# A change to a kernel

A Trainium2 kernel in Tile. Each change is traced through the code before it is run; then its result is given, and at the end why.

## The inputs

From the reference program:

~~~python
D_MODEL = 1024
BATCH = 1
SEQ = 256
DEPTH = 1
D_CONV = D_MODEL // 2
D_POOL = D_MODEL // 2
D_SC = D_MODEL // 2
CONV_A_K = 31
SC_K = 3
POOL_WINDOWS = (2, 4, 8, 16)
N_POOL_GROUPS = len(POOL_WINDOWS)
POOL_GROUP_DIM = D_POOL // N_POOL_GROUPS
POOL_OUT_DIM = D_MODEL // N_POOL_GROUPS
MAX_WINDOW = max(POOL_WINDOWS)
N_BRANCH = 3
PROJ_SPLITS = (D_CONV, 2 * D_CONV, 2 * D_CONV + D_POOL, 2 * D_CONV + D_POOL + D_SC,
               2 * D_CONV + D_POOL + 2 * D_SC, 2 * D_CONV + D_POOL + 3 * D_SC)
D_IN_PROJ = 2 * D_CONV + D_POOL + 3 * D_SC + N_BRANCH * D_MODEL
N_MEM = 256
XATTN_HEADS = 4
XATTN_HEAD_DIM = D_MODEL // XATTN_HEADS
MOE_GROUPS = 4
EXPERTS_PER_GROUP = 4
N_EXPERTS = MOE_GROUPS * EXPERTS_PER_GROUP
EXPERT_TOP_K = 2
D_EXPERT = D_MODEL // 4
EPS = 1e-6
GRID_W = 64
ATT_HEADS = 8
ATT_KV_HEADS = 2
ATT_HEAD_DIM = 64
ATT_Q_DIM = ATT_HEADS * ATT_HEAD_DIM
ATT_KV_DIM = ATT_KV_HEADS * ATT_HEAD_DIM
ATT_BLOCK = 128
ROPE_THETA = 10000.0
X_HEADS = 4
def setup_inputs(seed=0):
    out = dict(first_inputs(seed))
    for name, value in second_inputs(seed + 1).items():
        if name != "x":
            out[name + "_2"] = value
    return out
def setup_inputs(seed=0):
    import zlib
    import numpy as np
    out = dict(_drawn_inputs(seed))
    spreads = {}
    factors = {'pool_scale': 3.448,
     'norm_x_g': 8.0,
     'norm_mem_g': 3.503,
     'b_rg': 28.109,
     'b_re': 22.265,
     'q_norm_g_2': 8.0,
     'k_norm_g_2': 6.54,
     'conv_b_2': 3.912,
     'hg_lb_2': 2.778,
     'hg_out_norm_g_2': 3.006}
    for name, (base, spread) in spreads.items():
        noise = np.random.default_rng([zlib.crc32(name.encode()), seed]).standard_normal(out[name].shape)
        drawn = base * np.exp(spread * noise) if base else spread * noise
        out[name] = jnp.asarray(drawn.astype(out[name].dtype))
    for name, factor in factors.items():
        out[name] = (out[name] * factor).astype(out[name].dtype)
    return out
~~~

## The kernel

This version passes the check below. Parts that the changes do not touch are left out, as marked.

~~~python
import copy
from contextlib import ExitStack, contextmanager
import numpy as np
import concourse.bacc as bacc
import concourse.bass as bass
import concourse.tile as tile
from concourse import mybir
from concourse.bass_utils import run_bass_kernel_spmd
F32 = mybir.dt.float32
F32R = mybir.dt.float32r
U8 = mybir.dt.uint8
AF = mybir.ActivationFunctionType
# ... lines 13 to 16 left out
T = 256
D = 1024
EPS = 1e-6
# ... lines 20 to 25 left out
def weight_plan():
    plan = []
    def lin(name, groups, nk, rows=None):
        rows = np.arange(nk * P) if rows is None else rows
        for cols in groups:
            for k in range(0, nk, 2):
                plan.append((name, None, rows[k * P:(k + 2) * P], cols))
# ... lines 33 to 42 left out
    for cols in quads(0, 2):
        plan.append(("w_pool_grp", None, np.arange(P), cols))
# ... lines 45 to 52 left out
    def gate_up(e):
        for k in range(0, 8, 2):
            plan.append(("w_e_gu", e, np.arange(k * P, (k + 2) * P), np.arange(512)))
    gate_up(0)
    for e in range(16):
        if e < 15:
            gate_up(e + 1)
        for k in range(2):
            plan.append(("w_e_down", e, np.arange(k * P, (k + 1) * P), np.arange(1024)))
# ... lines 62 to 66 left out
    plan.append(("w_in_2", None, np.arange(1024), np.arange(3200, 3328)))
# ... lines 68 to 76 left out
    for i in range(0, 22, 2):
        if i < 18:
            up(i + 4)
        for k in range(i, i + 2):
            plan.append(("w_down_2", None, np.arange(k * P, (k + 1) * P), np.arange(1024)))
# ... lines 82 to 88 left out
VOFF = {}
# ... lines 90 to 111 left out
class Task:
    def __init__(self, gen, prio, ready):
        self.gen, self.prio, self.ready = gen, prio, ready
        self.pe, self.on, self.done, self.busy = False, None, False, False
    def at(self):
        t = 0.0 if self.on is None else self.on()
        return None if t is None or self.busy else max(self.ready, t)
# ... lines 119 to 123 left out
class Clock:
# ... lines 125 to 142 left out
    def issue(self, eng, cost, reads, writes, lag=0.0):
# ... lines 144 to 146 left out
        for ap in writes:
            name, lo, hi = self.span(ap)
            l = [e for e in self.log.get(name, ()) if not (lo <= e[0] and e[1] <= hi)]
            l.append([lo, hi, end, True, eng])
            self.log[name] = l
        for ap in reads:
# ... lines 153 to 158 left out
            else:
                l.append([lo, hi, end, False, eng])
# ... lines 161 to 190 left out
class Net:
# ... lines 192 to 196 left out
    def __init__(self, ctx, tc, aps, dbg=None):
# ... lines 198 to 201 left out
        self.S = Engine(self.c, tc.nc.scalar, "act")
# ... lines 203 to 205 left out
        self.stg = pool("stg", self.STG)
        self.wsp = pool("wsp", 4)
        self.big = pool("big", 8)
        self.sml = pool("sml", 3)
        self.pg = pool("pg", 4, space=PSUM)
# ... lines 211 to 214 left out
        self.live, self.held = [], {}
        self.pieces, off = [], 0
        for name, _, rows, cols in PLAN:
            nk, nc_ = len(rows) // P, len(cols)
            self.pieces.append((name, nk, nc_, off))
# ... lines 220 to 226 left out
    def tile(self, pool, shape, dt, tag, bufs):
# ... lines 228 to 233 left out
        ring.append(name)
# ... lines 235 to 252 left out
    def t1(self, w=256):
        return self.tile(self.sml, [P, 256], F32, "t1", 4)[:, :w]
    def t2(self, tag="t2", bufs=2, pool=None):
        return self.tile(pool or self.sml, [P, 2, T], F32, tag, bufs)
    def col(self, w, tag="col", bufs=8):
        return self.tile(self.sml, [P, 16 if tag == "col" else 8], F32, tag, bufs)[:, :w]
    def row(self, tag, bufs=1, pool=None):
        return self.tile(pool or self.sml, [P, T], F32, tag, bufs)
    def vec(self, name, i, n=1):
        o, _ = VOFF[name]
# ... lines 263 to 269 left out
    def spawn(self, gen, prio):
        t = Task(gen, prio, self.now)
        self.tasks.append(t)
        self.tasks.sort(key=lambda x: x.prio)
        return t
    def step(self, t):
        t.ready = t.at()
        t.busy, self.c.last = True, 0.0
        try:
            w = next(t.gen)
            t.pe, t.on = w is not None and w[0] == "pe", w[1] if w is not None else None
# ... lines 281 to 285 left out
    def runnable(self, t, late=False):
        at = t.at()
        if at is None or t.pe:
            return at is not None and at <= self.now
# ... lines 290 to 313 left out
    def split_weight(self, eng, n, src):
# ... lines 315 to 320 left out
        else:
# ... lines 322 to 327 left out
            if n in self.lent:
                view = self.lent.pop(n)
                if self.lending:
                    self.spare.append(view)
            self.load()
    def cost(self, n):
        name, nk, nc, _ = self.pieces[n]
        return nk * nc / 1024 * (1.3 if name.startswith("w_e") else 2.7)
    def load(self, most=1 << 30):
        while self.n_dma < min(len(self.pieces), most):
            _, nk, nc, off = self.pieces[self.n_dma]
            w = nk * nc
            if len(self.ringed) < self.STG:
                s = self.tile(self.stg, [P, 1024], F32, "stg", self.STG)[:, :w]
# ... lines 342 to 350 left out
    def lend(self, n):
        self.lending = True
        for _ in range(n):
# ... lines 354 to 361 left out
    def advance(self, goal=None):
        if goal is not None and self.runnable(goal, True):
# ... lines 364 to 368 left out
        if t is not None:
# ... lines 370 to 375 left out
    def need(self, t, until=None):
        while t is not None and not t.done and not (until and until()):
# ... lines 378 to 380 left out
            at = [x.at() - (0 if x.pe else self.AHEAD) for x in self.tasks if x.at() is not None]
# ... lines 382 to 384 left out
            else:
                x = next((x for x in [t] + self.tasks if x.at() is not None), None)
                if x is not None:
# ... lines 388 to 396 left out
    def bank(self, n=1):
# ... lines 398 to 404 left out
        bs = [self.bank_tile() for _ in range(n)]
        return bs[0] if n == 1 else bs
    def acquire(self, tag, n, most):
        yield None, lambda: 0.0 if self.held.get(tag, 0) + n <= most else None
        self.held[tag] = self.held.get(tag, 0) + n
    def bank_tile(self):
        b = self.tile(self.pm, [P, 512], F32, "m", 4)
        self.live.append(b.tensor.name)
# ... lines 413 to 417 left out
    def unbank(self, *bs):
        for b in bs:
            self.live.remove(b.tensor.name)
    def gtile(self):
        if len(self.gowner) >= 2:
            self.need(self.gowner[-2])
        self.gowner.append(None)
        return Group([self.gbank() for _ in range(2)])
    def gbank(self):
        return self.tile(self.pg, [P, 512], F32, "g", 4)
    def evac(self, gen, act=None, ks=(), prio=0):
        t = self.spawn(gen, prio)
        self.gowner[-1] = t
        if act is not None:
            for k in ks:
                act.dep[k] = t
        return t
    def take(self, name):
        nm, nk, ncol, _ = self.pieces[self.used]
        assert nm == name, (nm, name)
        while self.n_lo <= self.used:
            if not self.advance():
                self.force()
        hi, lo = self.whi.pop(self.used), self.wlo.pop(self.used)
        self.used += 1
        return [(hi[:, k * ncol:(k + 1) * ncol], lo[:, k * ncol:(k + 1) * ncol]) for k in range(nk)]
    def block(self, act, k):
        if not act.ok[k]:
            self.need(act.dep[k], lambda: act.ok[k])
    def settle(self, aps, out):
        at = self.c.when(aps, out)
        while at > self.now + 0.1 and self.advance():
            pass
    def mm(self, out, lhsT, rhs, start, stop):
        n = size(rhs)
        slow = rhs.dtype == F32
        self.c.issue("pe", 0.004 + n * (4 if slow else 1) / 2400.0, [lhsT, rhs], [out])
        self.nc.tensor.matmul(out, lhsT, rhs, start=start, stop=stop, skip_group_check=True)
    def transpose(self, out, in_, ident):
        self.c.issue("pe", 0.213, [in_], [out])
        self.nc.tensor.transpose(out, in_, ident)
    def lin(self, name, act, npc=4, nm=4):
        ps = self.gtile()
        nk, k = sum(self.pieces[self.used + i][1] for i in range(npc)), 0
        for _ in range(npc):
            for whi, wlo in self.take(name):
                self.block(act, k)
                self.settle((whi, wlo, act.hi[:, k], act.lo[:, k]), ps.flat)
                for m in range(nm):
                    ms = slice(m * P, (m + 1) * P)
                    self.mm(ps[:, m], whi[:, ms], act.hi[:, k], k == 0 and m % 2 == 0, False)
                    self.mm(ps[:, m], whi[:, ms], act.lo[:, k], False, False)
                    self.mm(ps[:, m], wlo[:, ms], act.hi[:, k], False, k == nk - 1)
                k += 1
                self.run()
        return ps
    def lin_tok(self, name, act, npc=4):
        ps = self.gtile()
        nk, k = sum(self.pieces[self.used + i][1] for i in range(npc)), 0
        for _ in range(npc):
            for whi, wlo in self.take(name):
                self.block(act, k)
                self.settle((whi, wlo, act.hi[:, k], act.lo[:, k]), ps.flat)
                w = whi.shape[1]
                for i in range(2):
                    o = ps.flat[i][:, :w]
                    tk = slice(i * P, (i + 1) * P)
                    self.mm(o, act.hi[:, k, tk], whi, k == 0, False)
                    self.mm(o, act.hi[:, k, tk], wlo, False, False)
                    self.mm(o, act.lo[:, k, tk], whi, False, k == nk - 1)
                k += 1
                self.run()
        return ps.flat
    def new_act(self, nk=8):
        if nk == 8:
            return Act(self.t8(F32R), self.t8(F32R), nk)
        if nk == 4:
            return Act(self.v4(F32R), self.v4(F32R), nk)
        p, tags = self.ph
        return Act(*[self.tile(p, [P, 2, T], F32R, "ea", 6) for _ in range(2)], nk)
    def split(self, act, k, n, src):
        self.S.copy(act.hi[:, k:k + n], src)
        self.V.tensor_sub(act.lo[:, k:k + n], src, act.hi[:, k:k + n])
        act.mark(k, n)
    def split_gain(self, act, x, gain, k):
        self.S.activation(act.hi[:, k], x[:, k], AF.Copy, scale=gain)
        self.V.scalar_tensor_tensor(act.lo[:, k], x[:, k], gain, act.hi[:, k], op0=ALU.mult, op1=ALU.subtract)
# ... lines 505 to 517 stand in the diff
        def add(self, x, gain=None, keep=None):
            net = self.net
            self.n += 1
            s = net.t2(*(keep, 2 if keep == "sq" else 1) if keep else ("sq", 2) if self.acc is not None else (self.tag, 1))
            if gain is None:
                net.S.activation(s, x, AF.Square)
            else:
                for i in range(2):
                    net.S.activation(s[:, i], x[:, i], AF.Square, scale=gain(i))
            if self.acc is None or keep:
                self.acc = self.acc or s
                self.tiles.append(s)
            else:
                net.V.tensor_add(self.acc, self.acc, s)
    def mean_bc(self, out, acc, ones, first=True, last=True):
        n = acc.shape[1]
        for i in range(n):
            self.mm(out, ones, acc[:, i], first and i == 0, last and i == n - 1)
    def mean_col(self, out, acc, first=False, last=True):
        for i in range(2):
            for j in range(2):
                self.mm(out[:, i:i + 1], acc[:, j, i * P:(i + 1) * P], self.ones1024[:, 0:1],
                        first and i == 0 and j == 0, last and j == 1)
    def rms(self, tiles, r, rc=None):
        b = yield from self.bank()
        for n, acc in enumerate(tiles):
            first, last = n == 0, n == len(tiles) - 1
            if n:
                yield "pe", lambda: self.c.when([acc])
            if r is not None:
                self.mean_bc(b[:, :T], acc, self.ones1024, first, last)
            if rc is not None:
                self.mean_col(b[:, T:T + 2], acc, first and r is None, last)
        yield
        if r is not None:
            self.rsqrt(r, b[:, :T], T)
        if rc is not None:
            self.rsqrt(rc, b[:, T:T + 2], 2)
        self.unbank(b)
    def memory(self, mem, gname, act, r=None, rc=None, first=None):
        m, st = self.t8(), self.Sum(self, "macc")
        def fetch(k, n):
            self.dma(self.nc.sync, m[:, k:k + n], mem[:, k:k + n])
        if first is None:
            fetch(0, 8)
        else:
            first(fetch)
        def parts():
            for k in range(8):
                if k % 2 == 0:
                    yield None, lambda: self.c.when([m[:, k:k + 2]])
                self.split_gain(act, m, self.vec(gname, k), k)
                if k % 2:
                    yield
            if r is not None:
                for k in range(0, 8, 2):
                    st.add(m[:, k:k + 2])
                    yield
        t = self.spawn(parts(), 2)
        act.dep = [t] * 8
        return (self.rms_task(st, t, None, rc, 2), self.rms_task(st, t, r, None, 6)) if r is not None else t
    def k_proj(self, name, act, g, kT, rt, r):
        ps = self.lin(name, act)
        def ev():
            yield from self.wait(rt)
            for j in range(2):
                self.V.tensor_mul(kT[:, 4 * g + 2 * j:4 * g + 2 * j + 2], ps[:, 2 * j:2 * j + 2], self.bc(r, 2))
                yield
        return self.evac(ev())
    def v_proj(self, name, act, g, v, rt, rc):
        ps = self.lin_tok(name, act)
        def ev():
            yield from self.wait(rt)
            for i in range(2):
                self.S.activation(v[:, i, g * 512:(g + 1) * 512], ps[i], AF.Copy, scale=rc[:, i:i + 1])
                yield
        return self.evac(ev())
    def softmax(self, ps, scale, nscale):
        nb, sm, rs = [self.col(2, "smx", 16) for _ in range(3)]
        self.V.tensor_reduce(nb, ps, axis=AX.X, op=ALU.max)
        self.V.tensor_mul(nb, nb, nscale)
        p = self.t2("prob", 4, self.ph[0])
        yield
        for i in range(2):
            self.S.activation(p[:, i], ps[:, i], AF.Exp, bias=nb[:, i:i + 1], scale=scale[:, i:i + 1],
# ... lines 603 to 608 left out
    def scales(self, rt, rc, by):
        sc = [self.col(2, "scl", 4) for _ in range(2)]
        def gen():
            yield from self.wait(rt)
            for t, b in zip(sc, (by, -by)):
                self.V.tensor_scalar(t, rc, b, None, op0=ALU.mult)
        return self.spawn(gen(), 0), sc
    def transpose_p(self, p):
# ... lines 617 to 621 left out
        pT = self.t2("probT", 2, self.ph[0])
# ... lines 623 to 626 left out
    def xhead(self, h, q, kT, v, out, deps, vdep, sc):
# ... lines 628 to 637 left out
        yield None, lambda: vdep[h // 2].ready if vdep[h // 2] is not None and vdep[h // 2].done else None
# ... lines 639 to 651 left out
    def xattn(self, name, act, rt, rc, kT, v, kdep, vdep, fill):
        out = self.new_act()
        self.warm(AF.Exp)
        sct, sc = self.scales(rt, rc, 1.0 / 16)
# ... lines 656 to 668 left out
    def consts(self):
# ... lines 670 to 673 left out
        self.eps = const("eps", 1, EPS)
        self.eps2 = const("eps2", 1, EPS * EPS)
# ... lines 676 to 714 left out
    def mixer(self, act, kproj):
        V, S = self.V, self.S
# ... lines 717 to 719 left out
        def a_ev(g, ps):
            s = self.t2("ev", 2)
# ... lines 722 to 725 left out
        for g in range(2):
            ps = self.lin(w, act)
            a_done.append(self.evac(a_ev(g, ps)))
# ... lines 729 to 734 left out
        def c_ev(g, ps):
            s = self.t2("ev", 2)
# ... lines 737 to 740 left out
        for g in range(2):
            ps = self.lin(w, act)
            c_done.append(self.evac(c_ev(g, ps)))
# ... lines 744 to 764 left out
        def gates(n=2):
# ... lines 766 to 770 left out
            for _ in range(n):
                ps = self.lin(w, act)
                sg = self.v4()
                out.append((sg, self.evac(ev(ps, sg))))
            return out
        g2 = gates()
        merged = [self.v4() for _ in range(2)]
# ... lines 778 to 812 left out
        def p_out(g, ps, dep):
            yield from self.wait(g1[g][1], dep)
            for s in self.PAIRS:
                t = self.t2()
# ... lines 817 to 823 left out
        for g in range(2):
            ps = self.gtile()
            (whi, wlo), = self.take("w_pool_grp")
            for m in range(4):
                ms, k = slice(m * P, (m + 1) * P), 2 * g + m // 2
                self.mm(ps[:, m], whi[:, ms], pact.hi[:, k], m % 2 == 0, False)
                self.mm(ps[:, m], whi[:, ms], pact.lo[:, k], False, False)
                self.mm(ps[:, m], wlo[:, ms], pact.hi[:, k], False, True)
# ... lines 832 to 836 left out
        def a_out(g, ps):
            yield from self.wait(g0[g][1], mdep[g])
            for j, s in enumerate(self.PAIRS):
                t = self.t2("ev", 2)
# ... lines 841 to 849 left out
    def conv_a(self, apad, done, aact):
        V, S = self.V, self.S
        acc = self.v4()
        for g in range(2):
            yield from self.wait(done[g])
            bs = (2 * g, 2 * g + 1)
            w = lambda b, j: self.vec("conv_a_w", b * 31 + j)
            for b in bs:
                S.activation(acc[:, b], apad[:, b, 0:T], AF.Identity, scale=w(b, 0), bias=self.vec("conv_a_b", b))
            yield
            for j in range(1, 31):
                for b in bs:
# ... lines 862 to 878 left out
        self.rsqrt(rl, var, T)
        self.unbank(b)
        yield
        for i in range(4):
            V.scalar_tensor_tensor(acc[:, i], acc[:, i], self.vec("ln_a_g", i), rl, op0=ALU.mult, op1=ALU.mult)
            S.activation(acc[:, i], acc[:, i], AF.Silu, bias=self.vec("ln_a_b", i))
# ... lines 885 to 888 left out
    def residual(self, name, act, gname):
# ... lines 890 to 905 left out
        for g in range(2):
            ps = self.lin(name, act)
            ts.append(self.evac(ev(g, ps), nxt, range(4 * g, 4 * g + 4)))
        return nxt, st, ts
    def rms_task(self, st, after, r, rc=None, prio=0):
        def gen():
            if after is not None:
                yield from self.wait(after)
                self.warm(AF.Abs_reciprocal_sqrt)
            yield from self.rms(st.tiles, r, rc)
        return self.spawn(gen(), prio)
    def pc(self, w):
        return self.col(2 * w, "rt", 24).rearrange("p (i e) -> p i e", i=2)
# ... lines 919 to 928 left out
    def route(self, rc, sel):
        V, S = self.V, self.S
# ... lines 931 to 935 left out
        l = self.t1(40).rearrange("p (i e) -> p i e", i=2)
        b4 = lambda t: t.to_broadcast([P, 2, 4])
        yield
        for i in range(2):
            V.scalar_tensor_tensor(l[:, i], lg[:, i], rc[:, i:i + 1], self.br, op0=ALU.mult, op1=ALU.add)
# ... lines 941 to 953 left out
        pr = self.t1(32).rearrange("p (i g e) -> p i g e", i=2, g=4)
# ... lines 955 to 979 left out
        _, oh2 = self.first_max(l2)
# ... lines 981 to 985 left out
        sv = self.col(16).rearrange("p (i e) -> p i e", i=2)
        V.tensor_copy(sv[:, :, 0:1], rc[:, :, None])
# ... lines 988 to 1006 left out
    def new_ea(self):
        return [self.tile(self.ph[0], [P, 2, P], F32R, "mea", 4) for _ in range(2)]
# ... lines 1009 to 1021 left out
    def overflow(self, xh, xl, loads):
        V, S = self.V, self.S
# ... lines 1024 to 1028 left out
        gt = lambda: Group([self.pg.tile([P, 512], F32, tag="g", name=self.name("g_")) for _ in range(2)])
# ... lines 1030 to 1038 left out
        for g in range(4):
# ... lines 1040 to 1055 left out
            for e in range(4):
# ... lines 1057 to 1063 left out
                for _ in self.expert_hidden(h, sc, e, ea):
# ... lines 1065 to 1087 left out
        self.S.activation(hi, ps, AF.Copy, scale=g)
        self.V.scalar_tensor_tensor(lo, ps, g, hi, op0=ALU.mult, op1=ALU.subtract)
    def moe(self, st, xdone, fill):
        V, S = self.V, self.S
        p = self.ph[0]
        rc = self.col(2, "rc", 2)
        rt = self.rms_task(st, xdone[1], None, rc)
        xh, xl = [self.t8(F32R).rearrange("p a t -> p (a t)").rearrange("p (i d) -> p i d", i=2) for _ in range(2)]
# ... lines 1096 to 1111 left out
        def routing():
            yield from self.wait(rt)
            yield from self.route(rc, sel)
# ... lines 1115 to 1120 left out
        of = lambda nm, e: [i for i, x in enumerate(PLAN) if x[:2] == (nm, e)]
# ... lines 1122 to 1133 left out
    def experts(self, xh, xl, sel, sc):
        V, S = self.V, self.S
# ... lines 1136 to 1164 left out
        dn = [self.bank_now().rearrange("p (a t) -> p a t", a=2) for _ in range(4)]
        def hidden(e):
# ... lines 1167 to 1169 left out
            for _ in range(4):
# ... lines 1171 to 1176 left out
        def combine(g, y, after):
# ... lines 1178 to 1183 left out
            for m in range(8):
                if m % 4 == 0:
                    yield "pe", lambda: 0.0 if after is None else after.ready if after.done else None
# ... lines 1187 to 1191 left out
        for e in range(16):
# ... lines 1193 to 1195 left out
            if e % 4 == 0:
                self.need(last)
                y = [self.gbank() for _ in range(2)]
# ... lines 1199 to 1209 left out
    def block1(self):
        x = self.x
        mem, rm, rmc = self.new_act(), self.row("rm"), self.col(2, "rmc", 1)
        def first(fetch):
            for i in range(4):
                self.load(i + 1)
                if i == 0:
                    self.dma(self.nc.sync, self.vecs, self.a["vecs"])
                fetch(2 * i, 2)
                if i:
                    ks = ((0, 4), (4, 6), (6, 8))[i - 1]
                    self.dma(self.nc.sync, x[:, ks[0]:ks[1]], self.a["xT"][:, ks[0]:ks[1]])
            self.load()
            self.dma(self.nc.sync, self.cst, self.a["cst"])
        mt = self.memory(self.a["memT"], "norm_mem_g", mem, rm, rmc, first)
        act, st, r = self.new_act(), self.Sum(self), self.row("r", 2)
        def squares():
            for k in range(0, 8, 2):
                yield None, lambda: self.c.when([x[:, k:k + 2]])
                st.add(x[:, k:k + 2])
                yield
        def start():
            yield from self.wait(rt)
            for k in range(0, 8, 2):
                h = self.t2()
                for i in range(2):
                    self.V.scalar_tensor_tensor(h[:, i], x[:, k + i], self.vec("norm_mix_g", k + i), r,
                                                op0=ALU.mult, op1=ALU.mult)
                self.split(act, k, 2, h)
                yield
        rt = self.rms_task(st, self.spawn(squares(), 1), r, None, 1)
        act.dep = [self.spawn(start(), 1)] * 8
        kT = self.t8()
        v = self.t8().rearrange("p a t -> p (a t)").rearrange("p (i d) -> p i d", i=2)
        vd = [self.v_proj("w_xkv", mem, 0, v, mt[0], rmc), None]
        kd = []
        def keys():
            self.spawn(self.late_consts(), 9)
            for g in range(2):
                kd.append(self.k_proj("w_xkv", mem, g, kT, mt[1], rm))
        with self.phase("mix", t4=8, pad=2, padw=286):
            mact = self.mixer(act, keys)
        act, st, xd = self.residual("w_o", mact, "norm_x_g")
        rc = self.col(2, "rc", 2)
        rt = self.rms_task(st, xd[1], None, rc)
        self.show("x1", x)
        def fill():
            vd[1] = self.v_proj("w_xkv", mem, 1, v, mt[0], rmc)
        with self.phase("xattn", t4=2):
            o = self.xattn("w_xq", act, rt, rc, kT, v, kd, vd, fill)
            self.drain(*o.dep)
        mem2 = self.new_act()
        self.rm2, self.rmc2 = self.row("rm"), self.col(2, "rmc", 1)
        self.mt2 = self.memory(self.a["memT_2"], "mem_norm_g_2", mem2, self.rm2, self.rmc2)
        _, st, xd = self.residual("w_xo", o, None)
        self.show("x2", x)
        self.kT2 = self.t8()
        def fill2():
            self.kd2 = [self.k_proj("w_xkv_2", mem2, g, self.kT2, self.mt2[1], self.rm2) for g in range(2)]
        with self.phase("moe"):
            dn = self.moe(st, xd, fill2)
        return dn
    def between(self, dn):
        V, x = self.V, self.x
        gg = self.cpool.tile([P, 8], F32, name="gg")
        V.tensor_mul(gg, self.vec("norm_f_g", 0, 8), self.vec("pre_mix_g_2", 0, 8))
        act = self.new_act()
        st, sg = self.Sum(self), self.Sum(self, "macc")
        r, rc, rf = self.row("r", 2), self.col(2, "rc", 2), self.row("rl")
        def first():
            for j in range(4):
                s = slice(2 * j, 2 * j + 2)
                V.tensor_add(x[:, s], x[:, s], dn[j])
                for k in (2 * j, 2 * j + 1):
                    self.split_gain(act, x, gg[:, k:k + 1], k)
                yield
            self.live = []
            for j in range(4):
                k = 2 * j
                st.add(x[:, k:k + 2])
                sg.add(x[:, k:k + 2], lambda i: self.vec("norm_f_g", k + i))
                yield
            self.warm(AF.Abs_reciprocal_sqrt)
# ... lines 1293 to 1316 stand in the diff
                V.scalar_tensor_tensor(x[:, k], x[:, k], self.vec("norm_f_g", k), rf, op0=ALU.mult, op1=ALU.mult)
                yield
        t = self.spawn(first(), 0)
        t2 = self.spawn(second(), 1)
        act.dep = [t] * 8
        self.xt = self.spawn(scale(), 8)
        return act, t, t2, r, rc
    def mixer2(self, act, rt, rct, r, rc):
        V, S = self.V, self.S
        flat = lambda t: t.rearrange("p a t -> p (a t)")
        lbv = self.vec("hg_lb_2", 0, 16).rearrange("p (d l b) -> p d l b", d=2, l=2)
        mx = self.col(8).rearrange("p (d b) -> p d b", d=2)
        e = self.col(16).rearrange("p (d l b) -> p d l b", d=2, l=2)
        lb = self.cpool.tile([P, 2, 4], F32, name="lb")
        lbm = self.cpool.tile([P, 2, 4], F32, name="lbm")
        def bounds():
            V.tensor_max(mx, lbv[:, :, 0], lbv[:, :, 1])
            for l in range(2):
                V.tensor_sub(e[:, :, l], lbv[:, :, l], mx)
            S.activation(e, e, AF.Exp)
            V.tensor_add(lb, e[:, :, 0], e[:, :, 1])
            V.reciprocal(lb, lb)
            V.tensor_mul(lb, lb, e[:, :, 0])
            V.tensor_scalar(lbm, lb, -1.0, 1.0, op0=ALU.mult, op1=ALU.add)
            yield
        bt = self.spawn(bounds(), 3)
        p = self.ph[0]
        w = "w_in_2"
        f, kk, qq = [self.t8().rearrange("p (d a) t -> p d a t", d=2) for _ in range(3)]
        q = self.v4()
        sg = self.v4()
        vt = p.tile([P, 2, 640], F32, name="vt")
        qa, ka = self.v4(), self.row("ka", 1, p)
        def f_ev(d, ps):
            yield from self.wait(rt, bt)
            for s in self.PAIRS:
                V.tensor_mul(f[:, d, s], ps[:, s], self.bc(r, 2))
                S.activation(f[:, d, s], f[:, d, s], AF.Sigmoid)
                yield
            for b in range(4):
                V.tensor_scalar(f[:, d, b], f[:, d, b], lbm[:, d, b:b + 1], lb[:, d, b:b + 1],
                                op0=ALU.mult, op1=ALU.add)
            yield
            S.activation(flat(kk[:, d]), flat(f[:, d]), AF.Identity, scale=-1.0, bias=1.0)
        fd = [self.evac(f_ev(d, self.lin(w, act))) for d in range(2)]
        def mul_r(dst, ps, fin=None):
            for s in self.PAIRS:
                V.tensor_mul(dst[:, s], ps[:, s], self.bc(r, 2))
                if fin is not None:
                    S.activation(dst[:, s], dst[:, s], fin)
                yield
        qd = self.evac(mul_r(q, self.lin(w, act), AF.Silu))
        deps = {"f": fd, "q": qd, "v": []}
        deps["hg"] = hg = self.spawn(self.hgrn(f, kk, qq, q, vt, sg, deps), 1)
        sqs = []
        def a_ev(ps):
            for s in self.PAIRS:
                S.copy(qa[:, s], ps[:, s])
                sq = self.t2("sq", 2)
                S.activation(sq, ps[:, s], AF.Square)
                sqs.append(sq)
                yield
        deps["a"] = self.evac(a_ev(self.lin(w, act)))
        def k_ev(ps):
            V.tensor_mul(ka, ps[:, 0], r)
            yield
            V.tensor_mul(sg[:, 0], ps[:, 1], r)
            V.tensor_mul(sg[:, 1:3], ps[:, 2:4], self.bc(r, 2))
        deps["k"] = self.evac(k_ev(self.lin(w, act)))
        heads = self.spawn(self.gqa(qa, ka, vt, deps, sqs, rct, rc), 2)
        def v_ev(g, ps):
            yield from self.wait(rct)
            for i in range(2):
                S.activation(vt[:, i, g * 320:(g + 1) * 320], ps[i][:, :320], AF.Copy, scale=rc[:, i:i + 1])
            yield
        for g in range(2):
            deps["v"].append(self.evac(v_ev(g, self.lin_tok(w, act))))
        def g_ev(ps):
            yield from self.wait(deps["k"])
            V.tensor_mul(sg[:, 3], ps[:, 0], r)
# ... lines 1397 to 1411 left out
    def gqa(self, qa, ka, vt, deps, sqs, rt, rc):
        V, S = self.V, self.S
        rq, rk = self.v4(), self.row("rk", 1, self.ph[0])[:, None]
        self.pairs, self.mact = [], None
        def pair(b):
            yield from self.acquire("prob", 2, 4)
            bs = yield from self.bank(2)
            sc = [x.rearrange("p (a t) -> p a t", a=2) for x in bs]
# ... lines 1420 to 1425 left out
            for j in range(2):
                p = yield from self.softmax(sc[j], *[t[:, :, b, j] for t in qs])
                probs.append(p)
                self.unbank(bs[j])
# ... lines 1430 to 1433 left out
            for j in range(2):
                pT = yield from self.transpose_p(probs[j])
                pTs.append(pT)
                yield
            self.held["prob"] -= 2
            yield None, lambda: None if self.mact is None else 0.0
# ... lines 1440 to 1454 left out
        ms = b[:, :16].rearrange("p (i b j) -> p i b j", i=2, b=4)
        for n in range(4):
            for i in range(2):
                self.mm(ms[:, i, n], sqs[n // 2][:, n % 2, i * P:(i + 1) * P], self.seg2, n == 0 and i == 0, True)
        yield
        qs = [self.col(16).rearrange("p (i b j) -> p i b j", i=2, b=4) for _ in range(2)]
        fl = [t.rearrange("p i b j -> p i (b j)") for t in qs]
        rb = rc[:, :, None].to_broadcast([P, 2, 8])
        m2, ri = self.t1(16), self.t1(16)
# ... lines 1464 to 1467 left out
        self.rsqrt(ri, m2, 16)
# ... lines 1469 to 1473 left out
        for n in range(0, 4, 2):
            x, y = qa[:, n:n + 2], rq[:, n:n + 2]
            sw = self.t2()
# ... lines 1477 to 1482 left out
        sq = self.t2("sq", 2)[:, 0]
# ... lines 1484 to 1487 left out
        rr = self.t1()
        self.rsqrt(rr, b[:, :T], T)
        self.unbank(b)
        V.scalar_tensor_tensor(ka, ka, self.vec("k_norm_g_2", 0), rr, op0=ALU.mult, op1=ALU.mult)
        sw = self.t1()
# ... lines 1493 to 1497 left out
    def hgrn(self, f, kk, qq, q, vt, sg, deps):
        V, S = self.V, self.S
# ... lines 1500 to 1504 left out
        at = self.t8().rearrange("p (i n) t -> p i n t", i=2)
# ... lines 1506 to 1538 left out
        for n_, h in enumerate(LEVELS):
# ... lines 1540 to 1546 left out
            for i in range(2):
                b = yield from prod(lambda n: xs[:, n * T + i * P:n * T + (i + 1) * P], lambda n: mixed(n, i, h))
                banks.append(b)
# ... lines 1550 to 1574 left out
        yield None, lambda: None if self.mact is None else 0.0
        mact = self.mact
        def tail(n):
# ... lines 1578 to 1584 left out
            sq, buf = self.t2("sq", 2), self.v4()
# ... lines 1586 to 1592 left out
            self.rsqrt(flat(rr), mb, 512)
# ... lines 1594 to 1598 left out
    def squared(self, st, y, banks, gname):
        V, S = self.V, self.S
        end = banks[-1][0] == 6
        if end:
            self.warm(AF.Abs_reciprocal_sqrt)
# ... lines 1604 to 1612 left out
    def lin_post(self, name, act, gname, gnext, fill=None, col=False):
# ... lines 1614 to 1617 left out
        return self.post(y, st, t, gnext, fill, col)
    def post(self, y, st, after, gnext, fill=None, col=False):
# ... lines 1620 to 1649 left out
        if col:
            rc = self.col(2, "rc", 2)
            return nxt, self.rms_task(sx, ft, None, rc), rc
        r2 = self.row("r", 2)
        return nxt, self.rms_task(sx, ft, r2), r2
    def down(self, dn, name, ea, first, last):
        def some(k, whi, wlo, blocks):
            for m in blocks:
                o, ms = dn[m // 2][:, m % 2], slice(m * P, (m + 1) * P)
                self.mm(o, whi[:, ms], ea.hi[:, k], first and k == 0 and m % 2 == 0, False)
                self.mm(o, whi[:, ms], ea.lo[:, k], False, False)
                self.mm(o, wlo[:, ms], ea.hi[:, k], False, last and k == 1)
# ... lines 1662 to 1673 left out
    def ffn(self, act, rt, r):
        V, S = self.V, self.S
        def hidden(i, ps, ea):
# ... lines 1677 to 1680 left out
            col = lambda m: (i + m) if m < 2 else 22 + i + m - 2
            for s in self.PAIRS:
                V.tensor_mul(u[:, s, 1:257], ps[:, s], self.bc(r, 2))
                for m in (s.start, s.start + 1):
                    S.activation(c[:, m], u[:, m, 0:T], AF.Identity, scale=self.vec("conv_w_2", col(m) * 3),
                                 bias=self.vec("conv_b_2", col(m)))
                yield
            for m in range(4):
                for j in (1, 2):
                    V.scalar_tensor_tensor(c[:, m], u[:, m, j:j + T], self.vec("conv_w_2", col(m) * 3 + j), c[:, m],
# ... lines 1691 to 1703 left out
        for i in range(0, 22, 2):
            if i < 18:
                ahead.append(group(i + 4))
            ea = ahead.pop(0)
            if dn is None:
                self.need(ea.dep[0])
                dn = [self.bank_now().rearrange("p (a t) -> p a t", a=2) for _ in range(4)]
# ... lines 1711 to 1716 left out
    def block2(self, dn, out):
        self.out = out
        act, rt, rct, r, rc = self.between(dn)
# ... lines 1720 to 1722 left out
        with self.phase("mix2", t4=6):
            mact = self.mixer2(act, rt, rct, r, rc)
# ... lines 1725 to 1729 left out
            act, rt, rc = self.lin_post("w_out_2", mact, "post_mix_g_2", "pre_x_g_2", lambda: fill(0), col=True)
        self.show("x5", self.x)
        with self.phase("xattn2", t4=2):
            o = self.xattn("w_xq_2", act, rt, rc, self.kT2, v, self.kd2, vd, lambda: fill(1))
# ... lines 1734 to 1769 left out
def layout(inp):
# ... lines 1771 to 1776 left out
    for name, n in VECS:
# ... lines 1778 to 1788 left out
        cols.append(b)
# ... lines 1790 to 1794 left out
    for name, e, rows, cs in PLAN:
# ... lines 1796 to 1804 left out
        parts.append(w.reshape(-1, P, n).transpose(1, 0, 2).reshape(-1))
# ... lines 1806 to 1819 left out
~~~

## The check

Each version is built for the chip and then run in the instruction-level simulator with its race detector on. The run must end, and the outputs must be finite and agree with the reference within bounds. A version can fail by a data race, a semaphore race, a deadlock, NaN or inf, wrong values, a read of memory that it has not written, or a refusal by the build. The simulator fills memory that was never written with NaN and refuses most reads of bytes that still belong to an earlier tile. Tile gives a tile its slot at its first write; tiles of one tag take their slots in the order in which the code first writes them, while other ready work may be reordered; a deadlock over slots is found when the kernel is built.

## Change 1, to the kernel above

~~~diff
--- before.py
+++ after.py
@@ -505,13 +505,19 @@
         act.mark(k)
     def warm(self, func):
         self.S.activation(self.scrap, self.eps, func)
-    def rsqrt(self, out, ms, w, eps=EPS, bias=None):
-        t = (lambda: self.t1(w)) if w <= 256 else (lambda: self.t2().rearrange("p a t -> p (a t)")[:, :w])
-        seed, a = t(), t()
-        self.S.activation(seed, ms, AF.Abs_reciprocal_sqrt, bias=self.eps if bias is None else bias)
+    def small(self, w):
+        return self.t1(w) if w <= 256 else self.t2().rearrange("p a t -> p (a t)")[:, :w]
+    def seed(self, ms, w, eps=None):
+        s = self.small(w)
+        self.S.activation(s, ms, AF.Abs_reciprocal_sqrt, bias=self.eps if eps is None else eps)
+        return s
+    def newton(self, out, ms, w, seed, eps=EPS):
+        a = self.small(w)
         self.V.scalar_tensor_tensor(a, ms, eps, seed, op0=ALU.add, op1=ALU.mult)
         self.V.scalar_tensor_tensor(a, a, -0.5, seed, op0=ALU.mult, op1=ALU.mult)
         self.V.scalar_tensor_tensor(out, a, 1.5, seed, op0=ALU.add, op1=ALU.mult)
+    def rsqrt(self, out, ms, w):
+        self.newton(out, ms, w, self.seed(ms, w))
     class Sum:
         def __init__(self, net, tag="acc"):
             self.net, self.acc, self.tag, self.tiles, self.n = net, None, tag, [], 0
@@ -1293,24 +1299,25 @@
             b, c = bs = yield from self.bank(2)
             self.mean_bc(b[:, :T], st.acc, self.ones1024)
             self.mean_bc(c[:, :T], sg.acc, self.ones1024)
-            yield
             self.mean_col(b[:, T:T + 2], st.acc)
             self.mean_col(c[:, T:T + 2], sg.acc)
-            def both(out, o, w):
-                m = self.t1(w)
+            yield
+            for o, w in ((0, T), (T, 2)):
+                m = self.small(w)
                 V.tensor_scalar(m, b[:, o:o + w], EPS, None, op0=ALU.mult)
                 V.tensor_add(m, m, c[:, o:o + w])
-                self.rsqrt(out, m, w, EPS * EPS, self.eps2)
-            both(r, 0, T)
-            bs_.append((both, b, bs))
+                both.append((m, self.seed(m, w, self.eps2)))
+            both.append(self.seed(b[:, :T], T))
+            both.append(bs)
+            self.newton(r, both[0][0], T, both[0][1], EPS * EPS)
         def second():
             yield from self.wait(t)
-            both, b, bs = bs_[0]
-            both(rc, T, 2)
-            yield
-            self.rsqrt(rf, b[:, :T], T)
+            _, (m, s), sf, bs = both
+            self.newton(rc, m, 2, s, EPS * EPS)
+            yield
+            self.newton(rf, bs[0][:, :T], T, sf)
             self.unbank(*bs)
-        bs_ = []
+        both = []
         def scale():
             yield from self.wait(t2)
             for k in range(8):
~~~

### Trace

**Step 1. The diff in order.**
Hunk 1 splits `rsqrt` into `small`, `seed` and `newton`. The scratch tags stay "t1" (4 buffers, `[P, 256]` fp32) for `w <= 256` and "t2" (2 buffers) above that. The `eps` and `bias` parameters leave `rsqrt`, and `newton` takes `eps`.
Hunk 2, in `between`, moves the two `mean_col` calls ahead of the `yield`. It replaces the closure `both` with a loop that builds two pairs (m, seed), then a third seed, then the bank pair, all kept in a list `both`. `first()` now runs one `newton`, and `second()` runs two on stored tiles. `bs_` is gone. PSUM tiles touched are `b` and `c`, columns 0 to 257.

**Step 2. Hunk 1 for the other callers.**
Old `rsqrt` made `seed, a = t(), t()`. The ACT write of `seed` came first, then the VectorE write of `a`. New `rsqrt(out, ms, w)` evaluates `self.seed(ms, w)` first, which makes and writes one tile, and then `newton` makes `a`. First-write order is seed, then a, as before, with two tiles of the tag in use at once.
For `self.rsqrt(flat(rr), mb, 512)` that is two "t2" tiles with two buffers, and both die at the third `scalar_tensor_tensor`. The printed callers `(rl, var, T)`, `(r, b[:, :T], T)`, `(rc, b[:, T:T + 2], 2)`, `(ri, m2, 16)` and `(rr, b[:, :T], T)` pass three arguments, so the shorter signature fits them. Calls in left-out lines cannot be checked.
Inside `newton` the parameter `seed` is a tile and shadows the method only locally. The arithmetic is a = (ms+eps)·s, then −0.5·a·s, then (a+1.5)·s, the same three lines.

**Step 3. Operands.**
`seed(b[:, :T], T)` has ScalarE read PSUM and write SBUF. `newton(rf, bs[0][:, :T], ...)` has VectorE read one PSUM tensor and one SBUF tensor. The PSUM page of the Trainium skill limits a VectorE instruction to one tensor input from PSUM, and the first STT has exactly one. `V.tensor_add(m, m, c[:, o:o + w])` likewise has one. Legal.

**Step 4. The moved `mean_col`.**
Question: does a start flag clear a neighbour's bits? `mean_bc(b[:, :T], st.acc, ...)` starts with `first and i == 0` true, which clears the bits of the whole bank over all four quadrants. `mean_col(b[:, T:T + 2], ...)` has default `first=False`, so every start is false. Columns 256 and 257 have clear bits: the j=0 matmul overwrites and the j=1 matmul adds. Bank `c` follows the same sequence with `sg.acc`.
Between the two calls on one bank stand only the matmuls of the other bank, so no later start hits the same bank. Moving the calls ahead of the `yield` changes only timing. This is sound.

**Step 5. Names and unpacking.**
`both = []` is bound in the enclosing scope before `spawn(first(), 0)`, and generators run only after that. At the end of `first()` it holds `[(m0,s0), (m1,s1), sf, bs]`, four elements. `_, (m, s), sf, bs = both` matches. `second()` waits on `t`, so the list is full. `both[0][0]` and `both[0][1]` are m0 and s0. `self.eps2` is EPS², which matches the `EPS * EPS` given to `newton`. The values would be right: r from m0, rc from m1, rf from b.

**Step 6. Slots of tag "t1" in `first()`.**
Question: how many tiles of the tag live at once? The lines are `m = self.small(w)` and `both.append((m, self.seed(m, w, self.eps2)))` in the loop, then `both.append(self.seed(b[:, :T], T))`, then `newton(r, ...)`, whose first line is `a = self.small(w)`. Since T = 256, `small(256)` takes the `w <= 256` arm, `t1(256)`, and `small(2)` also gives `t1`. `t1` always asks for tag "t1" with 4 buffers, whatever the width.

First writes, in code order with no `yield` between them:
- tile 1: m0, by `tensor_scalar`, trip o=0
- tile 2: s0, by the ACT write
- tile 3: m1, trip o=256
- tile 4: s1
- tile 5: sf, the ACT seed from `b`
- tile 6: `a` of `newton(r, ...)`

Last uses:
- m0 in the first STT of `newton(r)`, which writes tile 6
- s0 in the third STT of `newton(r)`
- m1 and s1 in `newton(rc)`, in `second()`
- sf in `newton(rf)`, later still

Assume the best case, all four slots free at tile 1. Tiles 1 to 4 take them. Tile 5 needs a slot given up by one of m0, s0, m1, s1. The earliest of those last uses is the STT reading m0, and that same instruction is the first write of tile 6.

**Step 7. Can reordering open it?**
Tile 6 could be served first only if the tag's order were broken, and tiles of one tag are first written in code order, so tile 6 comes after tile 5. Even if it did go first, it would need a slot too, and all four are held by tiles it or later work must still read: its own operands m0 and s0, and m1 and s1 for `newton(rc)`.
So sf waits for the release of m0, the release of m0 waits for the STT writing `a`, and `a` waits for its turn behind sf and for a slot. The cycle is closed inside straight-line code.

Could another tile's release break it? Older t1 tiles only take slots away, and later ones queue behind tile 5. The `yield` moved earlier does not help, since all six first writes follow it. The body of `tile()` at lines 228 to 233 is partly left out. The printed text passes the tag and a count of 4, and nothing printed releases a tile while a later reader exists.

**Step 8. Comparison with the old lines.**
The old `both(out, o, w)` made m, seed and a: three tiles, all dead at the call's last STT. The next call could reuse slots in order, so at most three were needed at once and four sufficed. The new order holds five (m0, s0, m1, s1, sf) before the first consumer, plus `a` as a sixth. The demand is six against four, so the count confirms step 7.

**Step 9. Remaining places.**
`second()` makes one more `a` per `newton`, tiles 7 and 8, which are never reached. `unbank(*bs)` still runs once, after the last PSUM read in program order. No wait was removed with the old `both`.

**Step 10. Weighing.**
PSUM flags, operands, names and values hold. The t1 tag needs five live tiles, then a sixth, with four buffers, and the first consumer sits behind the fifth. This does not depend on the schedule. The forecast is a slot deadlock in `between`, found when the kernel is built, before any value is computed.

Verdict before the run: it deadlocks (chance of passing: 3 in 100).

### Result

The version deadlocked.

~~~text
DeadlockException: Deadlock detected!
Tile stg1396_7601 (needed by I-7602, InstDMACopy from kernel.py::360) is waiting for a slot of tag 'stg' of pool 'stg' (bufs=6); all of that tag's slots are held by stg1352_7247, stg1355_7287, stg1358_7322, stg1363_7365, stg1370_7416, stg1375_7441.
Tile g1393_7585 (needed by I-7587, InstMatmult from kernel.py::455) is waiting for a slot of tag 'g' of pool 'pg' (bufs=4); all of that tag's slots are held by g1349_7238, g1350_7239, g1367_7400, g1368_7401.
Tile t11389_7545 (needed by I-7546, InstActivation from kernel.py::189) is waiting for a slot of tag 't1' of pool 'sml' (bufs=4); all of that tag's slots are held by t11385_7535, t11386_7538, t11387_7540, t11388_7543.
If the tiles on a line above must be live at the same time, raise bufs= for their tag or give some of them another tag.
  line 1822, in kernel: with tile.TileContext(nc) as tc:
~~~

## Trying a fix

Step 6 found it: `t11385` to `t11388` are its m0, s0, m1 and s1, and `t11389`, wanted by the `InstActivation`, is sf. The `stg` and `g` lines likely queue behind it. A repair must keep values stored for `second()` out of "t1".

~~~diff
--- before.py
+++ after.py
@@ -508,6 +508,6 @@
     def small(self, w):
         return self.t1(w) if w <= 256 else self.t2().rearrange("p a t -> p (a t)")[:, :w]
-    def seed(self, ms, w, eps=None):
-        s = self.small(w)
+    def seed(self, ms, w, eps=None, out=None):
+        s = self.small(w) if out is None else out
         self.S.activation(s, ms, AF.Abs_reciprocal_sqrt, bias=self.eps if eps is None else eps)
         return s
@@ -1303,10 +1303,10 @@
             self.mean_col(c[:, T:T + 2], sg.acc)
             yield
-            for o, w in ((0, T), (T, 2)):
-                m = self.small(w)
+            for out, o, w in ((r, 0, T), (rc, T, 2)):
+                m = self.small(w) if w == T else self.col(2, "scl", 4)
                 V.tensor_scalar(m, b[:, o:o + w], EPS, None, op0=ALU.mult)
                 V.tensor_add(m, m, c[:, o:o + w])
-                both.append((m, self.seed(m, w, self.eps2)))
-            both.append(self.seed(b[:, :T], T))
+                both.append((m, self.seed(m, w, self.eps2, out)))
+            both.append(self.seed(b[:, :T], T, out=rf))
             both.append(bs)
             self.newton(r, both[0][0], T, both[0][1], EPS * EPS)
~~~

Seeds now sit in `r`, `rc` and `rf`, and m1 in "scl", so `first()` needs two "t1" tiles, m0 and `a`, and none crosses into `second()`. The last line of `newton` becomes in place on its second input, as the `c[:, m]` line in `ffn` already is. No new tag needs space; printed users of "scl" are the two `xattn` calls. An early reader of `rc` or `rf` in a left-out line remains a small risk. Chance of passing: 91 in 100.

The patched version passed the check.

The run confirms that the patch cures the fault for the check; it was not run on a chip. All three seeds stay ahead, so the change is whole; `rc` and `rf` are merely occupied earlier. "A repair must keep values stored for `second()` out of "t1"" is too strong: with m1 and s1 elsewhere, m0, s0, sf and `a` fill four slots. The "scl" edit is spare by count: with the seeds in `r`, `rc` and `rf`, m0, m1 and `a` need three slots. The patch was not run without it.

## Why change 1 failed

The rule, which fits the message and the check's text: a tile keeps its slot until its last use, so a first write waits until the new tile and the tag's earlier tiles whose last uses are not done fit its buffers together. Before the change, in code order, each call of `both` finished with m, seed and `a` before the next call took any, so its demand stayed at three.

On a chip. The build stops while the instructions are being ordered, so no program exists and nothing reaches a chip.

The trace in hindsight. Steps 6 and 8 decided it, and their count holds: all six tiles are live at the first operation of `newton(r, ...)`. One phrase is wrong: step 7 says the `yield` moved earlier, while the diff puts it later, after the `mean_col` calls. Its point, that all six first writes follow the `yield`, holds.

Steps 2 and 7 touched left-out lines: unseen callers of `rsqrt`, and the body of `tile()`. The message settles the second by printing bufs=4 and four holders; the patched version, whose `rsqrt` takes the same arguments, settles the first by passing. The failing build stopped before any value existed, so it said nothing on the values in steps 3 to 5. The kernel's Python had run by then, since the instructions are ordered when the `with` block named in the message is left, so the names and the unpacking of step 5 had already held. The patched version keeps the moved `mean_col` calls and the unpacking, and its pass supports those steps. The trace named no second fault, and none showed.

To carry over. When a change computes several scratch tiles ahead and consumes them later, list the first writes of each tag in code order, the consumers' own outputs included, and at each one compare the tiles still to be used, plus the new one, with the tag's buffers. Count narrow tiles as full slots.
